# Depthwise convolution of the conformer block: channel blocks re-divided between TensorE and VectorE, with the diagonal-matrix ring, the PSUM banks and the GLU order rearranged around the new division

A Trainium2 kernel in raw Bass, reviewed for correctness before it was run.

## The reference

~~~python
import math
import jax, jax.numpy as jnp
from jax import lax
import numpy as np
D_MODEL = 1024
BATCH = 1
SEQ = 256
DEPTH = 2
N_HEADS = 8
HEAD_DIM = 64
QK_WIDTH = 2 * N_HEADS * HEAD_DIM
V_WIDTH = N_HEADS * 2 * HEAD_DIM
Q_BLOCK = 128
ATTN_SCALE = HEAD_DIM ** -0.5
CONV_WIDTH = 31
D_FF = 3584
N_EXPERTS = 8
TOP_K = 2
PLE_DIM = 256
N_EVEN = (DEPTH + 1) // 2
N_ODD = DEPTH // 2
NORM_EPS = 1e-6
LN_EPS = 1e-5
kernel_name = 'hybrid_diffattn_conformer_moe_ple'
def rms_norm(x, g):
    xf = x.astype(jnp.float32)
    y = xf * lax.rsqrt(jnp.mean(xf * xf, axis=-1, keepdims=True) + NORM_EPS)
    return (y * g.astype(jnp.float32)).astype(x.dtype)
def layer_norm(x, g, b):
    xf = x.astype(jnp.float32)
    mu = jnp.mean(xf, axis=-1, keepdims=True)
    xc = xf - mu
    y = xc * lax.rsqrt(jnp.mean(xc * xc, axis=-1, keepdims=True) + LN_EPS)
    return (y * g.astype(jnp.float32) + b.astype(jnp.float32)).astype(x.dtype)
def diff_attention(h, w_qkv, w_o, g_q, g_k, lam_q1, lam_k1, lam_q2, lam_k2, g_sub, lambda_init):
    B, S, _ = h.shape
    qkv = h @ w_qkv
    q, k, v = jnp.split(qkv, [QK_WIDTH, 2 * QK_WIDTH], axis=-1)
    q = rms_norm(q.reshape(B, S, N_HEADS, 2, HEAD_DIM), g_q)
    k = rms_norm(k.reshape(B, S, N_HEADS, 2, HEAD_DIM), g_k)
    vf = v.reshape(B, S, N_HEADS, 2 * HEAD_DIM).astype(jnp.float32)
    f32 = jnp.float32
    lam = (jnp.exp(jnp.sum(lam_q1.astype(f32) * lam_k1.astype(f32)))
           - jnp.exp(jnp.sum(lam_q2.astype(f32) * lam_k2.astype(f32)))
           + lambda_init)
    n_blocks = S // Q_BLOCK
    q_blocks = q.reshape(B, n_blocks, Q_BLOCK, N_HEADS, 2, HEAD_DIM).transpose(1, 0, 2, 3, 4, 5)
    starts = jnp.arange(n_blocks, dtype=jnp.int32) * Q_BLOCK
    k_pos = jnp.arange(S, dtype=jnp.int32)
    def block(args):
        qi, start = args
        s = jnp.einsum('bqhcd,bkhcd->bhcqk', qi, k,
                       preferred_element_type=jnp.float32) * ATTN_SCALE
        q_pos = start + jnp.arange(Q_BLOCK, dtype=jnp.int32)
        causal = k_pos[None, :] <= q_pos[:, None]
        s = jnp.where(causal, s, -jnp.inf)
        a = jax.nn.softmax(s, axis=-1)
        a = a[:, :, 0] - lam * a[:, :, 1]
        return jnp.einsum('bhqk,bkhe->bqhe', a, vf)
    o = lax.map(block, (q_blocks, starts))
    o = o.transpose(1, 0, 2, 3, 4).reshape(B, S, N_HEADS, 2 * HEAD_DIM)
    o = rms_norm(o, g_sub) * (1.0 - lambda_init)
    return o.reshape(B, S, V_WIDTH).astype(h.dtype) @ w_o
def conformer_conv(h, w_pw1, b_pw1, w_dw, b_dw, ln_g, ln_b, w_pw2, b_pw2):
    u = h @ w_pw1 + b_pw1
    a, g = jnp.split(u, 2, axis=-1)
    u = a * jax.nn.sigmoid(g)
    u = lax.conv_general_dilated(
        u, w_dw[:, None, :].astype(u.dtype), window_strides=(1,),
        padding=[(CONV_WIDTH - 1, 0)],
        dimension_numbers=('NWC', 'WIO', 'NWC'),
        feature_group_count=D_MODEL) + b_dw
    u = jax.nn.silu(layer_norm(u, ln_g, ln_b))
    return u @ w_pw2 + b_pw2
def swiglu(h, w_gate, w_up, w_down):
    return (jax.nn.silu(h @ w_gate) * (h @ w_up)) @ w_down
def moe_swiglu(h, w_router, b_router, w_gate, w_up, w_down):
    logits = (h @ w_router).astype(jnp.float32) + b_router.astype(jnp.float32)
    top_vals, top_idx = lax.top_k(logits, TOP_K)
    top_w = jax.nn.softmax(top_vals, axis=-1)
    gates = jnp.sum(jax.nn.one_hot(top_idx, N_EXPERTS, dtype=jnp.float32)
                    * top_w[..., None], axis=-2).astype(h.dtype)
    out = jnp.zeros_like(h)
    for e in range(N_EXPERTS):
        out = out + gates[..., e:e + 1] * swiglu(h, w_gate[e], w_up[e], w_down[e])
    return out
def _normal(key, shape, scale):
    return jax.random.normal(key, shape, jnp.float32) * scale
def setup_inputs(seed: int = 0) -> dict:
    key = jax.random.key(seed)
    ks = jax.random.split(key, 34)
    D = D_MODEL
    return {
        'x': _normal(ks[0], (BATCH, SEQ, D), 1.0),
        'p': _normal(ks[1], (DEPTH, BATCH, SEQ, PLE_DIM), 1.0),
        'mix_norm_g': 1.0 + _normal(ks[2], (DEPTH, D), 0.02),
        'ffn_norm_g': 1.0 + _normal(ks[3], (DEPTH, D), 0.02),
        'attn_w_qkv': _normal(ks[4], (N_EVEN, D, 2 * QK_WIDTH + V_WIDTH), D ** -0.5),
        'attn_w_o': _normal(ks[5], (N_EVEN, V_WIDTH, D), V_WIDTH ** -0.5),
        'attn_g_q': 1.0 + _normal(ks[6], (N_EVEN, 2, HEAD_DIM), 0.02),
        'attn_g_k': 1.0 + _normal(ks[7], (N_EVEN, 2, HEAD_DIM), 0.02),
        'attn_lam_q1': _normal(ks[8], (N_EVEN, HEAD_DIM), 0.1),
        'attn_lam_k1': _normal(ks[9], (N_EVEN, HEAD_DIM), 0.1),
        'attn_lam_q2': _normal(ks[10], (N_EVEN, HEAD_DIM), 0.1),
        'attn_lam_k2': _normal(ks[11], (N_EVEN, HEAD_DIM), 0.1),
        'attn_g_sub': 1.0 + _normal(ks[12], (N_EVEN, 2 * HEAD_DIM), 0.02),
        'conv_w_pw1': _normal(ks[13], (N_ODD, D, 2 * D), D ** -0.5),
        'conv_b_pw1': _normal(ks[14], (N_ODD, 2 * D), 0.02),
        'conv_w_dw': _normal(ks[15], (N_ODD, CONV_WIDTH, D), CONV_WIDTH ** -0.5),
        'conv_b_dw': _normal(ks[16], (N_ODD, D), 0.02),
        'conv_ln_g': 1.0 + _normal(ks[17], (N_ODD, D), 0.02),
        'conv_ln_b': _normal(ks[18], (N_ODD, D), 0.02),
        'conv_w_pw2': _normal(ks[19], (N_ODD, D, D), D ** -0.5),
        'conv_b_pw2': _normal(ks[20], (N_ODD, D), 0.02),
        'ffn_w_gate': _normal(ks[21], (N_EVEN, D, D_FF), D ** -0.5),
        'ffn_w_up': _normal(ks[22], (N_EVEN, D, D_FF), D ** -0.5),
        'ffn_w_down': _normal(ks[23], (N_EVEN, D_FF, D), D_FF ** -0.5),
        'moe_w_router': _normal(ks[24], (N_ODD, D, N_EXPERTS), D ** -0.5),
        'moe_b_router': _normal(ks[25], (N_ODD, N_EXPERTS), 0.01),
        'moe_w_gate': _normal(ks[26], (N_ODD, N_EXPERTS, D, D_FF), D ** -0.5),
        'moe_w_up': _normal(ks[27], (N_ODD, N_EXPERTS, D, D_FF), D ** -0.5),
        'moe_w_down': _normal(ks[28], (N_ODD, N_EXPERTS, D_FF, D), D_FF ** -0.5),
        'ple_w_proj': _normal(ks[29], (DEPTH, PLE_DIM, D), PLE_DIM ** -0.5),
        'ple_norm_g': 1.0 + _normal(ks[30], (DEPTH, D), 0.02),
        'ple_gate_norm_g': 1.0 + _normal(ks[31], (DEPTH, D), 0.02),
        'ple_w_gate': _normal(ks[32], (DEPTH, D, D), D ** -0.5),
    }
def reference(x, p, mix_norm_g, ffn_norm_g, attn_w_qkv, attn_w_o, attn_g_q, attn_g_k,
              attn_lam_q1, attn_lam_k1, attn_lam_q2, attn_lam_k2, attn_g_sub,
              conv_w_pw1, conv_b_pw1, conv_w_dw, conv_b_dw, conv_ln_g, conv_ln_b,
              conv_w_pw2, conv_b_pw2, ffn_w_gate, ffn_w_up, ffn_w_down,
              moe_w_router, moe_b_router, moe_w_gate, moe_w_up, moe_w_down,
              ple_w_proj, ple_norm_g, ple_gate_norm_g, ple_w_gate):
    for i in range(DEPTH):
        j = i // 2
        h = rms_norm(x, mix_norm_g[i])
        if i % 2 == 0:
            lambda_init = 0.8 - 0.6 * math.exp(-0.3 * i)
            x = x + diff_attention(h, attn_w_qkv[j], attn_w_o[j], attn_g_q[j], attn_g_k[j],
                                   attn_lam_q1[j], attn_lam_k1[j], attn_lam_q2[j],
                                   attn_lam_k2[j], attn_g_sub[j], lambda_init)
        else:
            x = x + conformer_conv(h, conv_w_pw1[j], conv_b_pw1[j], conv_w_dw[j], conv_b_dw[j],
                                   conv_ln_g[j], conv_ln_b[j], conv_w_pw2[j], conv_b_pw2[j])
        h = rms_norm(x, ffn_norm_g[i])
        if i % 2 == 0:
            x = x + swiglu(h, ffn_w_gate[j], ffn_w_up[j], ffn_w_down[j])
        else:
            x = x + moe_swiglu(h, moe_w_router[j], moe_b_router[j],
                               moe_w_gate[j], moe_w_up[j], moe_w_down[j])
        e = rms_norm(p[i] @ ple_w_proj[i], ple_norm_g[i])
        gate = jax.nn.sigmoid(rms_norm(x, ple_gate_norm_g[i]) @ ple_w_gate[i])
        x = x + gate * e
    return x
_drawn_inputs = setup_inputs
def setup_inputs(seed=0):
    import zlib
    import numpy as np
    out = dict(_drawn_inputs(seed))
    spreads = {}
    factors = {'attn_g_q': 3.215,
     'attn_g_k': 2.838,
     'attn_lam_k1': 5.923,
     'attn_lam_q2': 8.0,
     'attn_g_sub': 8.185,
     'conv_b_pw1': 16.524,
     'conv_b_dw': 9.254,
     'conv_ln_b': 18.328,
     'conv_b_pw2': 11.808,
     'moe_b_router': 12.682,
     'ple_norm_g': 46.787,
     'ple_gate_norm_g': 30.373,
     'ffn_norm_g': 4.997,
     'conv_ln_g': 48.831}
    for name, (base, spread) in spreads.items():
        noise = np.random.default_rng([zlib.crc32(name.encode()), seed]).standard_normal(out[name].shape)
        drawn = base * np.exp(spread * noise) if base else spread * noise
        out[name] = __import__('jax').numpy.asarray(drawn.astype(out[name].dtype))
    for name, factor in factors.items():
        out[name] = (out[name] * factor).astype(out[name].dtype)
    return out
~~~

## The kernel before

This version passed the check below.

Parts that the change does not touch are left out, as marked.

~~~python
from contextlib import ExitStack
import concourse.bass as bass
from concourse import mybir
F32 = mybir.dt.float32
F32R = mybir.dt.float32r
I32 = mybir.dt.int32
ACT = mybir.ActivationFunctionType
ALU = mybir.AluOpType
AX = mybir.AxisListType.X
P = 128
CW = 512
UNIT = 2 * CW
N_CONSTS = 12
N_LATE = 6
DVE_BLOCKS = [0, 1, 2, 3, 4]
PE_BLOCKS = [5, 6, 7]
RING = 14
SPLIT = 4
def program(nc, x, p, mix_norm_g, ffn_norm_g, attn_w_qkv, attn_w_o, attn_g_q, attn_g_k,
            attn_lam_q1, attn_lam_k1, attn_lam_q2, attn_lam_k2, attn_g_sub,
            conv_w_pw1, conv_b_pw1, conv_w_dw, conv_b_dw, conv_ln_g, conv_ln_b,
            conv_w_pw2, conv_b_pw2, ffn_w_gate, ffn_w_up, ffn_w_down,
            moe_w_router, moe_b_router, moe_w_gate, moe_w_up, moe_w_down,
            ple_w_proj, ple_norm_g, ple_gate_norm_g, ple_w_gate, out):
    _, S, D = x.shape
    T = S // P
    KT = D // P
    FF = ffn_w_gate.shape[2]
    STEPS = FF // CW
    NE = moe_w_router.shape[2]
    H = attn_w_o.shape[1] // P
    HD = P // 2
    TAPS = conv_w_dw.shape[1]
    NQKV = attn_w_qkv.shape[2] // CW
    NO = D // CW
    MAXFULL = (2 * S) // (P + 1)
    MAXJOBS = NE + 1
    NCOL = MAXJOBS + 1
    LAM0 = 0.2
    assert (T, KT, STEPS, NE, H, NQKV, NO) == (2, 8, 7, 8, 8, 6, 2) and 3 * STEPS * 2 % RING == 0
    EPS, LN_EPS = 1e-6, 1e-5
    NEG = -1e30
    U_QKV = 0
    U_WO = U_QKV + 4 * NQKV
    U_FFN = U_WO + 4 * NO
    JOB = 3 * STEPS * 4
    U_PROJ0 = U_FFN + JOB - 4
    U_GATE0 = U_FFN + JOB + 2
    U_PW1 = U_GATE0 + 4 * NO
    U_PW2 = U_PW1 + 16
    U_MOE = U_PW2 + 4 * NO
    U_PROJ1 = U_MOE
    U_GATE1 = U_PROJ1 + 2
    U_END = U_GATE1 + 4 * NO
# ... lines 55 to 57 left out
    with ExitStack() as ctx:
        def sb(name, shape, dt=F32, to=ctx):
            return to.enter_context(nc.sbuf_tensor(name, shape, dt))
        def sem(name):
            return ctx.enter_context(nc.semaphore(name))
# ... lines 63 to 65 left out
        xres = sb("residual", [P, T, D])
        ident = sb("identity", [P, P])
        iota = sb("iota", [P, P])
        upper = sb("strict_upper", [P, P])
        ones = sb("ones", [P, P])
        vecs = sb("column_vectors", [P, 96])
        taps = sb("conv_taps", [P, TAPS * KT])
        mask = sb("causal_mask", [P, P])
        small = sb("small", [P, 160])
# ... lines 75 to 80 left out
        def overlay(*specs):
            with ExitStack() as phase:
                return [sb(name, shape, dt, phase) for name, shape, dt in specs]
        hhi, = overlay(("h_rows_hi", [P, T, D], F32R))
        xn = sb("normed", [P, T, D])
        ahi, alo = overlay(("act_hi", [P, KT, S], F32R), ("act_lo", [P, KT, S], F32R))
        prob, amix, amixT, ident_r, mask_r = overlay(("prob", [P, 3, 2, 3 * P], F32), ("mixed_prob", [P, 2, 3 * P], F32),
                                    ("mixed_prob_T", [P, 2, 3 * P], F32),
                                    ("identity_r", [P, P], F32R), ("mask_r", [P, P], F32R))
        xehi, xelo, hlo = overlay(("job_act_hi", [P, KT, P], F32R), ("job_act_lo", [P, KT, P], F32R),
                                  ("h_rows_lo", [P, T, D], F32R))
        sb("act_region", [P, 2 * KT * S])
        v_sb, qT, kT, lamv = overlay(("values", [P, T, D], F32), ("q_T", [P, H, S], F32),
                                     ("k_T", [P, H, S], F32), ("lambda_vectors", [P, 4, HD], F32))
        sg, hid, hThi, hTlo, ysb, sel, selg, selT = overlay(
            ("silu_gate", [P, T, CW], F32), ("hidden", [P, T, CW], F32),
            ("hidden_T_hi", [P, T, CW], F32R), ("hidden_T_lo", [P, T, CW], F32R),
            ("expert_out", [P, D], F32), ("one_hot", [P, T, P], F32R),
            ("one_hot_gated", [P, T, P], F32), ("one_hot_gated_T", [P, S], F32))
        hrow, = overlay(("h_rows", [P, T, D], F32))
        cT, cy, csq = overlay(("conv_in_T", [P, KT, TAPS - 1 + S], F32), ("conv_out_T", [P, KT, S], F32),
                              ("conv_square", [P, KT, S], F32))
        emb, _, sgm, gbc, pThi, pTlo = overlay(
            ("embedding", [P, T, D], F32), ("beside_hidden_T", [P, D], F32), ("gate_sigmoid", [P, T, CW], F32),
            ("norm_row", [P, D], F32), ("p_T_hi", [P, 2, S], F32R), ("p_T_lo", [P, 2, S], F32R))
        _, pnat = overlay(("before_p_rows", [P, 3 * D], F32), ("p_rows", [P, T, 2 * P], F32))
        sb("stage_region", [P, KT * (TAPS - 1 + S) + 2 * KT * S])
        diag = csq[:, :, :].rearrange("p k (a n) -> p (k a) n", n=P)
        NDIAG = 2 * KT
        ps = ctx.enter_context(nc.psum_tensor("psum", [P, 8, CW], F32))
        eps, lneps = small[:, 0:1], small[:, 1:2]
        ssum, std, rstd = small[:, 2:4], small[:, 4:6], small[:, 6:8]
        ssq = small[:, 142:146]
        hsq, hstd, hrstd = small[:, 8:24], small[:, 24:40], small[:, 40:56]
        neglam, lamsum, lamexp = small[:, 56:57], small[:, 57:59], small[:, 59:61]
        gsub = small[:, 61:62]
        mx, nmx = small[:, 64:68], small[:, 68:80]
        psum_e, pinv = small[:, 80:92], small[:, 92:96]
        logits = small[:, 96:112].rearrange("p (t e) -> p t e", t=T)
        V_MIX, V_FFN, V_PLEG, V_BPW1, V_BDW, V_LNG, V_LNB, V_GQ, V_GK, V_GSUB = \
            0, 16, 32, 48, 64, 72, 80, 88, 89, 90
        NV = 91
        TAPROWS = TAPS * KT // 2
        stage_v = kT[0:NV, 0, 0:P]
        stage_t = [kT[0:TAPROWS, 1, 0:P], kT[0:TAPROWS, 2, 0:P]]
        piece_in = [sem(f"piece_in{i}") for i in range(RING)]
        hi_done = sem("hi_done")
        lo_done = sem("lo_done")
        unit_used = sem("unit_used")
        consts_in = sem("consts_in")
        late_in = sem("late_in")
        x_in = sem("x_in")
        p_in = sem("p_in")
# ... lines 134 to 234 left out
        class Order:
            def __init__(self, eng, s):
                self.eng, self.s, self.n = eng, s, 0
            def add(self, ins):
                ins.then_inc(self.s, 1)
                self.n += 1
                return self.n
            def wait(self, n):
                self.eng.wait_ge(self.s, n)
            def step(self, ins):
                self.wait(self.add(ins))
        def raw(u):
            return ring[:, (u // 2) % RING, (u % 2) * UNIT:(u % 2 + 1) * UNIT]
        block = ctx.enter_context(nc.Block())
        @block.sync
        def _(sp):
            def load(piece, src, j, kt=4):
                slot = piece % RING
                if piece >= RING:
                    sp.wait_ge(lo_done, after(2 * (piece - RING) + 2, JOB, j))
                dst = ring[:, slot, :].rearrange("p (t n) -> p t n", t=kt)
                sp.dma_start(dst, src).then_inc(piece_in[slot], 16)
            def columns(first, w, chunk, j=None):
                for k in range(2):
                    load(first + k, w[k * 4 * P:(k + 1) * 4 * P, chunk * CW:(chunk + 1) * CW]
                         .rearrange("(t p) n -> p t n", p=P), j)
            def feed_forward(first, wg, wu, wd, j=None, proj=None):
                def rows(at, s):
                    for half in range(2):
                        load(at + half, wd[s * CW:(s + 1) * CW, half * CW:(half + 1) * CW]
# ... lines 265 to 312 left out
        def _(pool):
            pool.memset(ident[:, :], 0.0).then_inc(pool_seq, 1)
            pool.memset(mask[:, :], 0.0).then_inc(pool_seq, 1)
            pool.memset(ones[:, :], 1.0).then_inc(pool_seq, 1)
            pool.wait_ge(pool_seq, 3)
            pool.affine_select(out=ident[:, :], in_=ident[:, :], compare_op=ALU.not_equal, fill=1.0,
# ... lines 319 to 325 left out
            for i, src in enumerate((attn_lam_q1, attn_lam_k1, attn_lam_q2, attn_lam_k2)):
                pool.dma_start(lamv[:, i, :], src.broadcast_to([P, HD])).then_inc(late_in, 16)
            pool.dma_start(wr[:, :, :], moe_w_router[0].rearrange("(t p) e -> p t e", p=P)).then_inc(late_in, 16)
            pool.dma_start(rbias[:, :], moe_b_router.broadcast_to([P, NE])).then_inc(late_in, 16)
# ... lines 330 to 341 left out
        def _(pe):
            def wait_unit(u, j):
                pe.wait_ge(lo_done, after(u + 1, JOB, j))
            def three(dst, ahi_, alo_, bhi_, blo_, first, last, **kw):
                pe.matmul(dst, ahi_, bhi_, start=first, stop=False, **kw)
                pe.matmul(dst, ahi_, blo_, start=False, stop=False, **kw)
                return pe.matmul(dst, alo_, bhi_, start=False, stop=last, **kw)
            def linear_unit(u, i, banks, tiles, j=None, ah=ahi, al=alo):
# ... lines 350 to 358 left out
                last.then_inc(unit_used, 1)
            def transpose_half(src, half, banks=4):
                for b in range(2):
                    bank = banks + 2 * half + b
# ... lines 363 to 437 left out
            pe.transpose(ps[:, 0, 2 * P:2 * P + TAPROWS], stage_t[1],
                         ident[0:TAPROWS, 0:TAPROWS]).then_inc(vecsT_ready, 1)
            pe.wait_ge(vecs_done, 1)
            pe.wait_ge(xn_done, 2)
# ... lines 442 to 503 left out
            def p_transpose(i, bank):
                pe.wait_ge(p_in, 32 * (i + 1))
                for k in range(2):
                    for t in range(T):
                        last = pe.transpose(ps[:, bank, k * S + t * P:k * S + (t + 1) * P],
                                            pnat[:, t, k * P:(k + 1) * P], ident[:, :])
                last.then_inc(pT_ready, 1)
            def p_project(u, j, i):
                pe.wait_ge(pTlo_done, i + 1)
                for k in range(2):
                    wait_unit(u + k, j)
                    s = (u + k) % SPLIT
                    for t in range(T):
                        if j is None and k == 0 and t == 1:
                            pe.wait_ge(hTlo_done, STEPS)
                        for half in range(2):
# ... lines 520 to 544 left out
            for c in range(4):
                pe.wait_ge(chunk_free, C_PW1 + c - 1)
                for i in range(4):
                    u = U_PW1 + 4 * c + i
                    if c == 0:
                        pe.wait_ge(alo_done, 16 + i + 1)
                    wait_unit(u, None)
                    for k in range(2):
                        kt = 2 * i + k
                        for b in range(4):
                            cols = slice(k * CW + b * P, k * CW + (b + 1) * P)
                            bank, at = 2 * (c % 2) + b // 2, (b % 2) * S
                            last = three(ps[:, bank, at:at + S], whi[:, u % SPLIT, cols],
                                         wlo[:, u % SPLIT, cols], ahi[:, kt, :], alo[:, kt, :],
                                         kt == 0 and b % 2 == 0, kt == KT - 1, skip_group_check=True)
                    last.then_inc(unit_used, 1)
                    if c == 0 and i == 1:
                        x_transpose(3, 1)
                if c == 0:
                    pe.wait_ge(rdiag_done, 1)
                    for t in range(T):
                        last = pe.matmul(ps[:, 4, t * P:(t + 1) * P], ones[:, :],
                                         xn[:, 0, S + t * P:S + (t + 1) * P], start=True, stop=True)
                    last.then_inc(rbc_ready, 1)
            n = 0
            pe.wait_ge(glu_done, 2)
            for ch in PE_BLOCKS:
                for k in range(TAPS):
                    pe.wait_ge(diag_done, n + 1)
                    pe.matmul(ps[:, ch - 1, 0:S], diag[:, n % NDIAG, :], cT[:, ch, k:k + S],
                              start=k == 0, stop=k == TAPS - 1).then_inc(diag_used, 1)
                    n += 1
            for n, ch in enumerate(DVE_BLOCKS[:4] + PE_BLOCKS + DVE_BLOCKS[4:]):
                if ch in PE_BLOCKS:
                    pe.wait_ge(convp_done, PE_BLOCKS.index(ch) + 1)
                else:
                    pe.wait_ge(conv_done, DVE_BLOCKS.index(ch) + 1)
                last = pe.matmul(ps[:, 7, 0:S], ones[:, :], cy[:, ch, :], start=n == 0, stop=n == KT - 1)
            last.then_inc(mean_ready, 1)
            for b in range(KT):
                pe.wait_ge(csq_done, b // 4 + 1)
                last = pe.matmul(ps[:, 3, 0:S], ones[:, :], csq[:, b, :], start=b == 0, stop=b == KT - 1)
            last.then_inc(var_ready, 1)
            linear(U_PW2, C_PW2, NO, 5, update=4)
            x_transpose(4, 1)
            for t in range(T):
                rows = slice(t * P, (t + 1) * P)
                for kt in range(KT):
                    pe.wait_ge(alo_done, 24 + kt // 2 + 1)
                    for a in (ahi, alo):
                        last = pe.matmul(ps[:, 0, 2 * t * NE:2 * (t + 1) * NE], a[:, kt, rows], wr2[:, kt, :],
                                         start=kt == 0 and a is ahi, stop=kt == KT - 1 and a is alo)
            last.then_inc(log_ready, 1)
            pe.wait_ge(rm_done, 1)
            m = small[:, 112:128].rearrange("p (t e) -> p t e", t=T)
            pe.matmul(ps[:, 1, 0:NE], upper[:, :], m[:, 0, :], start=True, stop=True)
            pe.matmul(ps[:, 1, NE:2 * NE], ones[:, :], m[:, 0, :], start=True, stop=False)
            pe.matmul(ps[:, 1, NE:2 * NE], upper[:, :], m[:, 1, :], start=False, stop=True)
            pe.matmul(ps[:, 1, 2 * NE:3 * NE], ones[:, :], m[:, 0, :], start=True, stop=False)
            pe.matmul(ps[:, 1, 2 * NE:3 * NE], ones[:, :], m[:, 1, :], start=False,
                      stop=True).then_inc(cnt_ready, 1)
            def gather(bank):
# ... lines 607 to 621 left out
            with pe.Fori(0, small_jobs) as j:
                def side(place):
                    if place == 2:
                        for t in range(T):
                            last = pe.transpose(ps[:, 3, t * P:(t + 1) * P], selg[:, t, :], ident[:, :])
                        last.then_inc(selT_ready, 1)
                    if place == STEPS:
# ... lines 629 to 663 left out
        def _(act):
            def split_hi(u, j):
                act.wait_ge(piece_in[(u // 2) % RING],
                            after(16 * (u // 2 // RING + 1), 16 * (JOB // 2 // RING), j))
                if u >= SPLIT:
                    act.wait_ge(unit_used, after(u - SPLIT + 1, JOB, j))
                act.activation(whi[:, u % SPLIT, :], raw(u), ACT.Copy).then_inc(hi_done, 1)
            split = Splitter(split_hi)
            own = Order(act, act_seq)
# ... lines 673 to 678 left out
            for at, src in ((V_GQ, attn_g_q), (V_GK, attn_g_k)):
                act.dma_start(kT[at:at + 1, 0, 0:P], src.rearrange("l c n -> l (c n)")).then_inc(consts_in, 16)
            act.dma_start(kT[V_GSUB:V_GSUB + 1, 0, 0:P], attn_g_sub).then_inc(consts_in, 16)
            def square_half(r, half):
# ... lines 683 to 686 left out
            def root(r):
                act.wait_ge(sum_done, r)
                act.activation(std, ssum, ACT.Sqrt, bias=eps, scale=1.0 / D).then_inc(std_done, 1)
            def hi_half(tp, half, gain, banks=4):
                for b in range(2):
# ... lines 692 to 696 left out
                    ins.then_inc(ahi_done, 1)
            def vec(at):
                return lambda kt: vecs[:, at + kt:at + kt + 1]
            act.wait_ge(x_in, 16 * T)
            act.activation(xn[:, 0, :], xres[:, 0, :], ACT.Square, accum_out=ssum[:, 0:1]).then_inc(first_a, 1)
            act.wait_ge(first_a, 1)
            act.wait_ge(first_d, 1)
            act.activation(std, ssum, ACT.Sqrt, bias=eps, scale=1.0 / D).then_inc(first_std, 1)
            act.wait_ge(vecs_done, 1)
            for half in range(2):
# ... lines 707 to 715 left out
            for c in range(NQKV):
                q = U_QKV + 4 * c + 3
                pair = ps[:, 2 * (c % 2):2 * (c % 2) + 2, :]
                if c < 4:
                    split.to(q + 4)
                    act.wait_ge(unit_used, q + 1)
                    if c:
                        act.wait_ge(qk_ssq, c)
                    act.activation(xn[:, :, CW:D], pair, ACT.Square).then_inc(qk_sq, 1)
                    act.wait_ge(qk_ssq, c + 1)
                    act.activation(hstd, hsq, ACT.Sqrt, bias=eps, scale=1.0 / HD).then_inc(qk_std, 1)
                    split.to(q + 6)
                    qk_transposed(c)
                else:
                    split.to(q + 4)
                    act.wait_ge(unit_used, q + 1)
                    act.activation(v_sb[:, :, (c - 4) * CW:(c - 3) * CW], pair, ACT.Copy).then_inc(v_done, 1)
            act.activation(ident_r[:, :], ident[:, :], ACT.Copy)
            act.activation(mask_r[:, :], mask[:, :], ACT.Copy).then_inc(mask_r_done, 1)
            act.wait_ge(late_in, 16 * N_LATE)
            act.activation(wr2[:, :, 0:NE], wr[:, :, :], ACT.Copy).then_inc(wr_done, 1)
            act.wait_ge(lam_part, 1)
            act.activation(lamexp, lamsum, ACT.Exp).then_inc(lam_part, 1)
# ... lines 739 to 750 left out
            def head_out(h):
                act.wait_ge(o_ready, h + 1)
                for t in range(T):
                    n = own.add(act.activation(xn[:, t, h * P:(h + 1) * P], ps[:, 6 + h % 2, t * P:(t + 1) * P],
                                               ACT.Square, accum_out=hsq[:, t * H + h:t * H + h + 1]))
                own.wait(n)
                act.activation(xn[:, :, h * P:(h + 1) * P],
                               ps[:, 6 + h % 2, 0:S].rearrange("p (t n) -> p t n", t=T),
                               ACT.Copy).then_inc(o_done, 1)
            split.to(U_WO + 4)
            exps(0)
            for h in range(H):
# ... lines 763 to 765 left out
                if h >= 2:
                    act.wait_ge(o_ready, h - 1)
                act.activation(amixT[:, h % 2, :], ps[:, 4 + h % 2, 0:3 * P], ACT.Copy).then_inc(amT_done, 1)
                if h:
                    head_out(h - 1)
            head_out(H - 1)
            act.activation(hstd, hsq, ACT.Sqrt, bias=eps, scale=1.0 / P).then_inc(on_step, 1)
            for half in range(2):
                hi_half(4, half, lambda kt: gsub)
            def feed_forward(u0, n0, tiles, j, side):
                u, up = u0, 2 // (3 - tiles)
                def hidden_hi(n):
                    act.wait_ge(hT_ready, after(n, STEPS, j))
                    act.activation(hThi[:, 0:tiles, :], ps[:, up:up + tiles, :], ACT.Copy).then_inc(hThi_done, 1)
                for s in range(STEPS):
                    n = n0 + s
# ... lines 782 to 790 left out
                    else:
                        for t in range(tiles):
                            ins = act.activation(sg[:, t, :], ps[:, t, :], ACT.Silu, scale=rstd[:, t:t + 1])
                    ins.then_inc(silu_done, 1)
                    side(s, u + 4)
                    u += 12 if s else 8
                side(STEPS, u)
                split.to(u + 4)
                hidden_hi(n0 + STEPS)
                return u
            q = U_WO + 7
            split.to(q + 2)
# ... lines 803 to 809 left out
            act.activation(pThi[:, :, :], ps[:, 4, :].rearrange("p (k n) -> p k n", k=2),
                           ACT.Copy).then_inc(pThi_done, 1)
            root(1)
            act.wait_ge(rstd_done, 1)
            feed_forward(U_FFN, 0, T, None, lambda place, u: None)
            def embed_root(i, u_proj, j):
# ... lines 816 to 819 left out
                own.step(ins)
                act.activation(hstd[:, 0:2], hsq[:, 0:2], ACT.Sqrt, bias=eps, scale=1.0 / D).then_inc(e_std, 1)
            def gate_sigmoid(i, c, q, j):
                act.wait_ge(unit_used, after(q + 1, JOB, j))
                if c:
                    act.wait_ge(chunk_free, (C_GATE1 if i else C_GATE0) + 1)
                for t in range(T):
                    ins = act.activation(sgm[:, t, :], ps[:, 4 + 2 * c + t, :], ACT.Sigmoid, scale=rstd[:, t:t + 1])
                ins.then_inc(sgm_done, 1)
            split.to(U_PROJ0 + 5)
# ... lines 830 to 833 left out
            hi_half(12, 0, vec(V_PLEG))
            split.to(q + 4)
            square_half(2, 1)
            split.to(q + 6)
            hi_half(12, 1, vec(V_PLEG))
            root(2)
            act.wait_ge(rstd_done, 2)
            q = U_GATE0 + 3
            split.to(q + 4)
            gate_sigmoid(0, 0, q, None)
            split.to(q + 6)
            square_half(3, 0)
            hi_half(16, 0, vec(V_MIX + KT))
            q += 4
            split.to(q + 4)
            gate_sigmoid(0, 1, q, None)
            split.to(q + 5)
            square_half(3, 1)
            split.to(q + 6)
            hi_half(16, 1, vec(V_MIX + KT))
            root(3)
            split.to(q + 8)
            act.wait_ge(rbc_ready, 1)
            act.activation(xn[:, 1, S:2 * S], ps[:, 4, 0:S], ACT.Copy).then_inc(rbc_done, 1)
            for cc in range(2):
                q = U_PW1 + 8 * cc + 7
                split.to(q + 4)
                act.wait_ge(glu_in, cc + 1)
                for b in range(4):
                    ch = 4 * cc + b
                    ins = act.activation(csq[:, b, :], csq[:, b, :], ACT.Sigmoid,
                                         bias=vecs[:, V_BPW1 + KT + ch:V_BPW1 + KT + ch + 1])
                ins.then_inc(glu_sig, 1)
            def conv_out(i):
                ch = PE_BLOCKS[i]
                act.wait_ge(diag_used, TAPS * (i + 1))
                act.activation(cy[:, ch, :], ps[:, ch - 1, 0:S], ACT.Identity,
                               bias=vecs[:, V_BDW + ch:V_BDW + ch + 1]).then_inc(convp_done, 1)
            split.to(U_PW2 + 4)
            act.wait_ge(glu_done, 2)
            n = 0
            for i, ch in enumerate(PE_BLOCKS):
                for k in range(TAPS):
                    if n >= NDIAG:
                        act.wait_ge(diag_used, n - NDIAG + 1)
                    act.activation(diag[:, n % NDIAG, :], ident[:, :], ACT.Copy,
                                   scale=taps[:, k * KT + ch:k * KT + ch + 1]).then_inc(diag_done, 1)
                    n += 1
                    if i and k == 4:
                        conv_out(i - 1)
            conv_out(len(PE_BLOCKS) - 1)
            act.wait_ge(mean_ready, 1)
            act.activation(xn[:, 0, 0:S], ps[:, 7, 0:S], ACT.Copy, scale=1.0 / D).then_inc(mean_done, 1)
            for b in range(2):
                act.wait_ge(cent_done, b + 1)
                act.activation(csq[:, 4 * b:4 * b + 4, :], cy[:, 4 * b:4 * b + 4, :],
                               ACT.Square).then_inc(csq_done, 1)
            act.wait_ge(var_ready, 1)
            act.activation(xn[:, 0, CW:CW + S], ps[:, 3, 0:S], ACT.Sqrt, bias=lneps,
                           scale=1.0 / D).then_inc(cstd_done, 1)
            for b in range(KT):
                act.wait_ge(cn_done, b // 2 + 1)
                act.activation(csq[:, b, :], cy[:, b, :], ACT.Silu, bias=vecs[:, V_LNB + b:V_LNB + b + 1],
                               scale=vecs[:, V_LNG + b:V_LNG + b + 1]).then_inc(cs_done, 1)
                if b % 2:
                    act.wait_ge(cs_done, b + 1)
                    act.activation(ahi[:, b - 1:b + 1, :], csq[:, b - 1:b + 1, :], ACT.Copy).then_inc(ahi_done, 1)
            q = U_PW2 + 7
            split.to(q + 2)
            square_half(4, 0)
            hi_half(20, 0, vec(V_FFN + KT))
            split.to(q + 4)
            square_half(4, 1)
            hi_half(20, 1, vec(V_FFN + KT))
            root(4)
            for t in range(T):
                act.wait_ge(hf_done, t + 1)
                act.activation(hhi[:, t, :], hrow[:, t, :], ACT.Copy).then_inc(hhi_done, 1)
            act.wait_ge(r_step, 1)
            act.activation(small[:, 140:142], small[:, 138:140], ACT.Exp).then_inc(r_step, 1)
            def gather_hi(n, j):
                for b in range(2):
                    act.wait_ge(xe_ready, after(n + b + 1, 2, j))
                    act.activation(xehi[:, 4 * b:4 * b + 4, :],
                                   ps[:, 2 + b, :].rearrange("p (k n) -> p k n", k=4),
                                   ACT.Copy).then_inc(xehi_done, 1)
            gather_hi(0, None)
            split.to(U_MOE + 4)
            act.wait_ge(tab_done, 1)
            small_jobs, jobs = job_counts(act)
            with act.Fori(0, small_jobs) as j:
                def side(place, u):
                    if place == 2:
                        split.to(u + 8)
                        act.wait_ge(selT_ready, j + 1)
                        act.activation(selT[:, :], ps[:, 3, 0:S], ACT.Copy).then_inc(selT_done, 1)
                split.j, split.next = j, U_MOE + 4
                u = feed_forward(U_MOE, STEPS, 1, j, side)
                gather_hi(2, j)
                for half in range(2):
                    split.to(u + 6 + half)
                    act.wait_ge(unit_used, after(u + 2 * half + 2, JOB, j))
                    act.activation(ysb[:, half * CW:(half + 1) * CW], ps[:, 4 + 2 * half, :],
                                   ACT.Copy).then_inc(y_done, 1)
                split.to(U_MOE + JOB + 4)
            for half in range(2):
# ... lines 940 to 947 left out
            act.activation(pThi[:, :, :], ps[:, 0, :].rearrange("p (k n) -> p k n", k=2),
                           ACT.Copy).then_inc(pThi_done, 1)
            for half in range(2):
                square_half(5, half)
# ... lines 952 to 961 left out
        def _(dve):
# ... lines 963 to 992 left out
            def add_half(half, q, banks, r):
# ... lines 994 to 996 left out
                dve.wait_ge(x_half, 2 * (r - 1) + half + 1)
            def vec(at):
                return lambda kt: vecs[:, at + kt:at + kt + 1]
            dve.memset(eps, EPS)
# ... lines 1001 to 1062 left out
            for h in range(H):
# ... lines 1064 to 1072 left out
                for t in range(T):
                    n = own.add(dve.tensor_scalar(amix[:, b, parts[t]], prob[:, b3, 0, parts[t]],
                                                  pinv[:, 2 * t:2 * t + 1], None, ALU.mult))
                own.wait(n)
                for t in range(T):
                    ins = dve.scalar_tensor_tensor(amix[:, b, parts[t]], prob[:, b3, 1, parts[t]],
# ... lines 1079 to 1148 left out
            def embed_norm(i):
                dve.wait_ge(e_std, i + 1)
                own.step(dve.reciprocal(hrstd[:, 0:2], hstd[:, 0:2]))
                for t in range(T):
                    n = own.add(dve.scalar_tensor_tensor(
                        emb[:, t, :], ps[:, 2 * t:2 * t + 2, :].rearrange("p b n -> p (b n)"),
                        hrstd[:, t:t + 1], gbc[:, :], ALU.mult, ALU.mult))
                own.wait(n)
                dve.sem_inc(e_done, 1)
            def gated_add(i, c, r):
# ... lines 1159 to 1192 left out
            for t in range(T):
                n = own.add(dve.tensor_scalar(xn[:, 0, S + t * P:S + (t + 1) * P], ident[:, :], rstd[:, t:t + 1],
                                              None, ALU.mult))
            own.wait(n)
            dve.sem_inc(rdiag_done, 1)
            own.step(dve.memset(cT[:, :, 0:TAPS - 1], 0.0))
            def glu_scale(cc):
                dve.wait_ge(unit_used, U_PW1 + 8 * cc + 8)
                rbc = xn[:, 1:2, S:2 * S].broadcast_to([P, 4, S])
                dve.tensor_tensor(csq[:, 0:4, :], ps[:, 2:4, :].rearrange("p b (a n) -> p (b a) n", n=S), rbc,
                                  ALU.mult).then_inc(glu_in, 1)
                own.step(dve.tensor_tensor(csq[:, 4:8, :], ps[:, 0:2, :].rearrange("p b (a n) -> p (b a) n", n=S),
                                           rbc, ALU.mult))
                dve.wait_ge(glu_in, cc + 1)
                dve.sem_inc(chunk_free, 2)
            def glu(cc):
                dve.wait_ge(glu_sig, cc + 1)
                for b in range(4):
                    ch = 4 * cc + b
                    n = own.add(dve.scalar_tensor_tensor(
                        cT[:, ch, TAPS - 1:TAPS - 1 + S], csq[:, 4 + b, :],
                        vecs[:, V_BPW1 + ch:V_BPW1 + ch + 1], csq[:, b, :], ALU.add, ALU.mult))
                own.wait(n)
                dve.sem_inc(glu_done, 1)
            q = U_PW1 + 7
            split.to(q + 4)
            dve.wait_ge(rbc_done, 1)
            glu_scale(0)
            glu(0)
            for blocks in (DVE_BLOCKS[:4], DVE_BLOCKS[4:]):
                first = blocks[0] == 0
                last_of = {}
                for k in range(TAPS):
                    if first and k < 5:
                        split.to(q + 5 + k)
                    if first and k == 9:
                        glu_scale(1)
                    if first and k == 11:
                        glu(1)
                    if first and 12 <= k < 16:
                        split.to(q + 9 + k - 11)
                    for ch in blocks:
                        src, w = cT[:, ch, k:k + S], taps[:, k * KT + ch:k * KT + ch + 1]
                        if k == 0:
                            last_of[ch] = own.add(dve.tensor_scalar(
                                cy[:, ch, :], src, w, vecs[:, V_BDW + ch:V_BDW + ch + 1], ALU.mult, ALU.add))
                            continue
                        own.wait(last_of[ch])
                        ins = dve.scalar_tensor_tensor(cy[:, ch, :], src, w, cy[:, ch, :], ALU.mult, ALU.add)
                        if k < TAPS - 1:
                            last_of[ch] = own.add(ins)
                        else:
                            ins.then_inc(conv_done, 1)
            dve.wait_ge(mean_done, 1)
            for b in range(2):
                dve.tensor_tensor(cy[:, 4 * b:4 * b + 4, :], cy[:, 4 * b:4 * b + 4, :],
                                  xn[:, 0:1, 0:S].broadcast_to([P, 4, S]), ALU.subtract).then_inc(cent_done, 1)
            dve.wait_ge(cstd_done, 1)
            own.step(dve.reciprocal(xn[:, 1, 0:S], xn[:, 0, CW:CW + S]))
            for b in range(4):
                dve.tensor_tensor(cy[:, 2 * b:2 * b + 2, :], cy[:, 2 * b:2 * b + 2, :],
                                  xn[:, 1:2, 0:S].broadcast_to([P, 2, S]), ALU.mult).then_inc(cn_done, 1)
            for b in range(4):
                dve.wait_ge(ahi_done, 20 + b + 1)
                dve.tensor_tensor(alo[:, 2 * b:2 * b + 2, :], csq[:, 2 * b:2 * b + 2, :],
                                  ahi[:, 2 * b:2 * b + 2, :].bitcast(F32), ALU.subtract).then_inc(alo_done, 1)
            dve.wait_ge(b_in, 16)
            for t in range(T):
                row4 = xres[:, t, :].rearrange("p (a n) -> p a n", a=4)
                n = own.add(dve.tensor_tensor(row4, row4, cT[:, 0:4, 0:2 * P], ALU.add))
            own.wait(n)
            q = U_PW2 + 3
            split.to(q + 4)
            add_half(0, q, 0, 4)
            dve.sem_inc(chunk_free, 1)
            square_half(4, 0)
            q += 4
# ... lines 1270 to 1290 left out
            for part in range(2):
                for t in range(T):
                    at = (2 * t + part) * NE
                    n = own.add(dve.scalar_tensor_tensor(logits[:, t, :], ps[:, 0, at:at + NE], rstd[:, t:t + 1],
                                                         logits[:, t, :] if part else rbias[:, :],
                                                         ALU.mult, ALU.add))
                own.wait(n)
            def top(src, mval, hot):
                own.step(dve.reduce_max(mval, src, AX))
                own.step(dve.tensor_tensor(cand, src, row(mval), ALU.is_equal))
                own.step(dve.tensor_tensor(cand, cand, back, ALU.mult))
                own.step(dve.reduce_max(g12[:, 0:2], cand, AX))
# ... lines 1303 to 1321 left out
            FAR = 10000.0
# ... lines 1323 to 1358 left out
            NJ = NCOL - 1
# ... lines 1360 to 1368 left out
            for i, (v, _) in enumerate(rows_of):
                n = own.add(dve.tensor_tensor(grid(1 + i), hot, by_expert(v), ALU.mult))
            own.wait(n)
            for i, (_, dst) in enumerate(rows_of):
                n = own.add(dve.reduce_sum(dst, grid(1 + i), AX))
            own.wait(n)
            for t in range(T):
                own.step(dve.tensor_scalar(rest, pos8[:, t, 0:1], -float(P), None, ALU.add))
# ... lines 1377 to 1442 left out
INPUTS = ["x", "p", "mix_norm_g", "ffn_norm_g", "attn_w_qkv", "attn_w_o", "attn_g_q", "attn_g_k",
# ... lines 1444 to 1448 left out
def kernel(**inputs):
# ... lines 1450 to 1454 left out
    for name in INPUTS:
        a = np.ascontiguousarray(inputs[name])
        arrays[f"in_{name}"] = a
        args.append(nc.dram_tensor(f"in_{name}", a.shape, mybir.dt.from_np(a.dtype), kind="ExternalInput").ap())
    args.append(nc.dram_tensor("out", inputs["x"].shape, F32, kind="ExternalOutput").ap())
# ... lines 1460 to 1463 left out
~~~

## The change

The change balances the 31-tap convolution by giving TensorE channel blocks 0 to 3 and VectorE blocks 4 to 7. TensorE can start as soon as the first GLU half is written, instead of waiting for both. The scaled-identity matrices move from `csq` into an eight-slot ring in the upper halves of the two `xn` rows, so ScalarE can build them while `csq` still serves the GLU. The four convolution accumulators take PSUM banks 4 to 7, and the layer-norm mean moves to bank 0.

~~~diff
--- before.py
+++ after.py
@@ -11,10 +11,10 @@
 CW = 512
 UNIT = 2 * CW
 N_CONSTS = 12
 N_LATE = 6
-DVE_BLOCKS = [0, 1, 2, 3, 4]
-PE_BLOCKS = [5, 6, 7]
+PE_BLOCKS = [0, 1, 2, 3]
+DVE_BLOCKS = [4, 5, 6, 7]
 RING = 14
 SPLIT = 4
 def program(nc, x, p, mix_norm_g, ffn_norm_g, attn_w_qkv, attn_w_o, attn_g_q, attn_g_k,
             attn_lam_q1, attn_lam_k1, attn_lam_q2, attn_lam_k2, attn_g_sub,
@@ -104,10 +104,12 @@
             ("embedding", [P, T, D], F32), ("beside_hidden_T", [P, D], F32), ("gate_sigmoid", [P, T, CW], F32),
             ("norm_row", [P, D], F32), ("p_T_hi", [P, 2, S], F32R), ("p_T_lo", [P, 2, S], F32R))
         _, pnat = overlay(("before_p_rows", [P, 3 * D], F32), ("p_rows", [P, T, 2 * P], F32))
         sb("stage_region", [P, KT * (TAPS - 1 + S) + 2 * KT * S])
-        diag = csq[:, :, :].rearrange("p k (a n) -> p (k a) n", n=P)
-        NDIAG = 2 * KT
+        NDIAG = 8
+        def diag(n):
+            at = CW + n % 4 * P
+            return xn[:, n % NDIAG // 4, at:at + P]
         ps = ctx.enter_context(nc.psum_tensor("psum", [P, 8, CW], F32))
         eps, lneps = small[:, 0:1], small[:, 1:2]
         ssum, std, rstd = small[:, 2:4], small[:, 4:6], small[:, 6:8]
         ssq = small[:, 142:146]
@@ -566,21 +568,21 @@
                         last = pe.matmul(ps[:, 4, t * P:(t + 1) * P], ones[:, :],
                                          xn[:, 0, S + t * P:S + (t + 1) * P], start=True, stop=True)
                     last.then_inc(rbc_ready, 1)
             n = 0
-            pe.wait_ge(glu_done, 2)
+            pe.wait_ge(glu_done, 1)
             for ch in PE_BLOCKS:
                 for k in range(TAPS):
                     pe.wait_ge(diag_done, n + 1)
-                    pe.matmul(ps[:, ch - 1, 0:S], diag[:, n % NDIAG, :], cT[:, ch, k:k + S],
+                    pe.matmul(ps[:, 4 + ch, 0:S], diag(n), cT[:, ch, k:k + S],
                               start=k == 0, stop=k == TAPS - 1).then_inc(diag_used, 1)
                     n += 1
-            for n, ch in enumerate(DVE_BLOCKS[:4] + PE_BLOCKS + DVE_BLOCKS[4:]):
+            for n, ch in enumerate(PE_BLOCKS + DVE_BLOCKS):
                 if ch in PE_BLOCKS:
                     pe.wait_ge(convp_done, PE_BLOCKS.index(ch) + 1)
                 else:
                     pe.wait_ge(conv_done, DVE_BLOCKS.index(ch) + 1)
-                last = pe.matmul(ps[:, 7, 0:S], ones[:, :], cy[:, ch, :], start=n == 0, stop=n == KT - 1)
+                last = pe.matmul(ps[:, 0, 0:S], ones[:, :], cy[:, ch, :], start=n == 0, stop=n == KT - 1)
             last.then_inc(mean_ready, 1)
             for b in range(KT):
                 pe.wait_ge(csq_done, b // 4 + 1)
                 last = pe.matmul(ps[:, 3, 0:S], ones[:, :], csq[:, b, :], start=b == 0, stop=b == KT - 1)
@@ -854,37 +856,40 @@
             root(3)
             split.to(q + 8)
             act.wait_ge(rbc_ready, 1)
             act.activation(xn[:, 1, S:2 * S], ps[:, 4, 0:S], ACT.Copy).then_inc(rbc_done, 1)
-            for cc in range(2):
-                q = U_PW1 + 8 * cc + 7
-                split.to(q + 4)
+            def sigmoids(cc):
                 act.wait_ge(glu_in, cc + 1)
                 for b in range(4):
                     ch = 4 * cc + b
                     ins = act.activation(csq[:, b, :], csq[:, b, :], ACT.Sigmoid,
                                          bias=vecs[:, V_BPW1 + KT + ch:V_BPW1 + KT + ch + 1])
                 ins.then_inc(glu_sig, 1)
+            def diagonals(first, n):
+                for m in range(first, n):
+                    i, k = m // TAPS, m % TAPS
+                    if m >= NDIAG:
+                        act.wait_ge(diag_used, m - NDIAG + 1)
+                    at = k * KT + PE_BLOCKS[i]
+                    act.activation(diag(m), ident[:, :], ACT.Copy, scale=taps[:, at:at + 1]).then_inc(diag_done, 1)
+                    if i and k == 4:
+                        conv_out(i - 1)
             def conv_out(i):
                 ch = PE_BLOCKS[i]
                 act.wait_ge(diag_used, TAPS * (i + 1))
-                act.activation(cy[:, ch, :], ps[:, ch - 1, 0:S], ACT.Identity,
+                act.activation(cy[:, ch, :], ps[:, 4 + ch, 0:S], ACT.Identity,
                                bias=vecs[:, V_BDW + ch:V_BDW + ch + 1]).then_inc(convp_done, 1)
+            split.to(U_PW1 + 7 + 4)
+            sigmoids(0)
+            diagonals(0, NDIAG)
+            split.to(U_PW1 + 15 + 4)
+            diagonals(NDIAG, NDIAG + 4)
+            sigmoids(1)
             split.to(U_PW2 + 4)
-            act.wait_ge(glu_done, 2)
-            n = 0
-            for i, ch in enumerate(PE_BLOCKS):
-                for k in range(TAPS):
-                    if n >= NDIAG:
-                        act.wait_ge(diag_used, n - NDIAG + 1)
-                    act.activation(diag[:, n % NDIAG, :], ident[:, :], ACT.Copy,
-                                   scale=taps[:, k * KT + ch:k * KT + ch + 1]).then_inc(diag_done, 1)
-                    n += 1
-                    if i and k == 4:
-                        conv_out(i - 1)
+            diagonals(NDIAG + 4, TAPS * len(PE_BLOCKS))
             conv_out(len(PE_BLOCKS) - 1)
             act.wait_ge(mean_ready, 1)
-            act.activation(xn[:, 0, 0:S], ps[:, 7, 0:S], ACT.Copy, scale=1.0 / D).then_inc(mean_done, 1)
+            act.activation(xn[:, 0, 0:S], ps[:, 0, 0:S], ACT.Copy, scale=1.0 / D).then_inc(mean_done, 1)
             for b in range(2):
                 act.wait_ge(cent_done, b + 1)
                 act.activation(csq[:, 4 * b:4 * b + 4, :], cy[:, 4 * b:4 * b + 4, :],
                                ACT.Square).then_inc(csq_done, 1)
@@ -1213,37 +1218,30 @@
                         cT[:, ch, TAPS - 1:TAPS - 1 + S], csq[:, 4 + b, :],
                         vecs[:, V_BPW1 + ch:V_BPW1 + ch + 1], csq[:, b, :], ALU.add, ALU.mult))
                 own.wait(n)
                 dve.sem_inc(glu_done, 1)
-            q = U_PW1 + 7
-            split.to(q + 4)
+            split.to(U_PW1 + 7 + 4)
             dve.wait_ge(rbc_done, 1)
             glu_scale(0)
             glu(0)
-            for blocks in (DVE_BLOCKS[:4], DVE_BLOCKS[4:]):
-                first = blocks[0] == 0
-                last_of = {}
-                for k in range(TAPS):
-                    if first and k < 5:
-                        split.to(q + 5 + k)
-                    if first and k == 9:
-                        glu_scale(1)
-                    if first and k == 11:
-                        glu(1)
-                    if first and 12 <= k < 16:
-                        split.to(q + 9 + k - 11)
-                    for ch in blocks:
-                        src, w = cT[:, ch, k:k + S], taps[:, k * KT + ch:k * KT + ch + 1]
-                        if k == 0:
-                            last_of[ch] = own.add(dve.tensor_scalar(
-                                cy[:, ch, :], src, w, vecs[:, V_BDW + ch:V_BDW + ch + 1], ALU.mult, ALU.add))
-                            continue
-                        own.wait(last_of[ch])
-                        ins = dve.scalar_tensor_tensor(cy[:, ch, :], src, w, cy[:, ch, :], ALU.mult, ALU.add)
-                        if k < TAPS - 1:
-                            last_of[ch] = own.add(ins)
-                        else:
-                            ins.then_inc(conv_done, 1)
+            split.to(U_PW1 + 15 + 4)
+            glu_scale(1)
+            split.to(U_PW2 + 4)
+            glu(1)
+            last_of = {}
+            for k in range(TAPS):
+                for ch in DVE_BLOCKS:
+                    src, w = cT[:, ch, k:k + S], taps[:, k * KT + ch:k * KT + ch + 1]
+                    if k == 0:
+                        last_of[ch] = own.add(dve.tensor_scalar(
+                            cy[:, ch, :], src, w, vecs[:, V_BDW + ch:V_BDW + ch + 1], ALU.mult, ALU.add))
+                        continue
+                    own.wait(last_of[ch])
+                    ins = dve.scalar_tensor_tensor(cy[:, ch, :], src, w, cy[:, ch, :], ALU.mult, ALU.add)
+                    if k < TAPS - 1:
+                        last_of[ch] = own.add(ins)
+                    else:
+                        ins.then_inc(conv_done, 1)
             dve.wait_ge(mean_done, 1)
             for b in range(2):
                 dve.tensor_tensor(cy[:, 4 * b:4 * b + 4, :], cy[:, 4 * b:4 * b + 4, :],
                                   xn[:, 0:1, 0:S].broadcast_to([P, 4, S]), ALU.subtract).then_inc(cent_done, 1)
~~~

## The check

The check is the build for the chip, then a run in the instruction-level simulator with its race detector on. The run must end, and the outputs must be finite and agree with the reference within bounds. The ways it can end:

A. it passes
B. a data race: two accesses to the same memory (SBUF, PSUM or DRAM) that nothing orders, a PSUM bank conflict among them
C. a semaphore race: a wait that different increments can meet, or an increment or clear that is not ordered with a wait and can change what the wait sees
D. deadlock or hang: instructions wait on each other for ever, whether the build finds the cycle, the simulator stops, or the run times out
E. NaN or inf turns up in an output or on the way
F. wrong values: finite, but they differ from the reference by more than the check allows
G. a read of memory that was never written or still holds another tile's data, or an access out of bounds
H. the build refuses the kernel: no space, an operand or instruction that the hardware rules do not allow, or a check of the builder such as low-precision accumulation
I. the chip stops the program with an error

## The review, before the run

**Diagonal ring in `xn`.** `diag(n)` covers columns 512–1023 of rows 0 and 1. The `rdiag` data is in row 0, columns 256–511. The broadcast rstd is in row 1, columns 256–511. Neither overlaps the ring.
- The earlier squares in these columns appear closed by `root(3)`, which waits on `sum_done`.
- Reuse is guarded by `act.wait_ge(diag_used, m - NDIAG + 1)`, so matmul m-8 has finished. Reads are guarded by `pe.wait_ge(diag_done, n + 1)`. There are 124 increments on each side.
- The later write `xn[:, 0, CW:CW + S]` reuses slots 0 and 1 only after `mean_ready` and `var_ready`. Safe.

**Convolution input.** PE reads `cT` blocks 0–3 after `pe.wait_ge(glu_done, 1)`. `glu(0)` writes exactly those blocks, and the padding memset is stepped before it. `glu(1)` writes blocks 4–7, which are disjoint. Safe.

**`csq`.** It no longer holds diagonals. `glu_scale(1)` overwrites it after the `own.wait(n)` in `glu(0)`, and `sigmoids(1)` waits for `glu_in` 2. Safe.

**Banks 4–7.** Bank 4 held the rstd broadcast, and ACT's read reaches PE through `rbc_done`, `glu_scale(0)` and `glu_done`. Banks 5–7 held transposed x, whose readers are closed by `alo_done` 20. `conv_out` reads bank 4+ch after `diag_used` reaches 31(i+1). Safe.

**Progress.** `split.to` is exclusive.
- ACT builds eight diagonals without waiting, then splits through U_PW1+18, which needs unit U_PW1+14 used.
- DVE has already freed chunks 2 and 3 and makes the matching low parts.
- Diagonals 8–11 need only four convolution matmuls.
- `sigmoids(1)` needs `glu_scale(1)`, which needs PW1 complete.
- Both engines reach U_PW2+4 in a compatible order. No cycle found.

**Counts.** `convp_done` reaches 4 and `conv_done` reaches 4, and the visible waits match.

**Bank 0, the mean.** This place deserves the least trust. PW1 chunk 2 leaves its result in banks 0 and 1. `glu_scale(1)` reads banks 2 and 3 in a first instruction that carries `.then_inc(glu_in, 1)`. Only then does a second instruction read `ps[:, 0:2, :]`. That second read is published by its own-step wait and `dve.sem_inc(chunk_free, 2)`.

The new writer is `pe.matmul(ps[:, 0, 0:S], ones[:, :], cy[:, ch, :], start=n == 0, ...)`. For n = 0 it waits only for `convp_done` 1. Its possible paths back to DVE include:
- `glu_done` 1, which precedes `glu_scale(1)`.
- PW1's `lo_done` waits, which concern splits made before `glu_scale(1)`.
- PW1's `chunk_free` waits, the last being C_PW1+2, met by `glu_scale(0)`.
- ACT's `glu_in` 2 through `sigmoids(1)`, `diag_done` and `convp_done`, which covers the first instruction of `glu_scale(1)` but not the second.
- ACT's `piece_in` waits, whose loads depend on low parts 28 units earlier.

None covers the read of banks 0 and 1. The waits on `conv_done` would cover it, but the new order `PE_BLOCKS + DVE_BLOCKS` puts them at n = 4 to 7, after four matmuls have written bank 0. The old code had `glu_done` 2 and used bank 7 for the mean.

In time, 124 matmuls lie between, so the values would probably survive. A happens-before detector still sees a PE write against an unordered DVE read. The Trainium skill's "PSUM — Partial Sum Buffer" asks for semaphore guards by bank and quadrant, and this pair has none.

**A second doubt, in omitted code.** The pw2 bias lands in `cT[:, 0:4, 0:2*P]`, tracked by `b_in`. Blocks 0–3 are now read by PE rather than DVE. If that DMA waits on `conv_done`, it no longer covers those reads. If it waits on the mean, it does.

**Numerics and shapes.** The diagonals are still F32 [P, P], each accumulation group has its own bank, and all 31 taps and the bias are applied once per block. PW2's reuse of bank 0 is ordered by `mean_done`, `cent_done` and `csq_done`.

A 0.20, B 0.68, C 0.02, D 0.04, E 0.01, F 0.02, G 0.01, H 0.02, I 0.00

Forecast: B

## The result

The version failed with a data race.

~~~text
PsumBankConflict: PSUM bank conflict (core 0): PE WRITE(psum) and the earlier DVE READ(psum) both use PSUM bank 0, partitions 0-31, and nothing orders them: the earlier instruction is DVE instruction #355 and engine PE is only synchronized with DVE instructions through #354. Two engines may not access one 2048-byte PSUM bank within the same 32-partition quadrant at the same time, reads included and whether or not their bytes overlap (here partitions 0-127 on DVE and 0-127 on PE): the bank is one single-ported RAM per partition and the hardware does not arbitrate. On trn2 the NEFF runs to completion and NRT reports TRAINIUM_NC_ERROR_TYPE_PSUM_COLLISION (NRT_EXEC_COMPLETED_WITH_ERR, code 1004), a colliding read can return corrupted data and a colliding Activation or DVE write is mostly dropped; measured for every pairing of a PE write, an Activation read or write and a DVE read or write in one block, clean across quadrants and across banks. Order the two with a semaphore wait, or put them on different banks. (neuron-cc's scheduler fences such pairs, in a pass concourse does not run; Tile serializes the accesses to each PSUM bank.)
Prior Instruction I-8971 : DVE TensorTensor out=[dt.float32@conv_square_set+1024:[[2048, 128], [1, 1024]]] in=[dt.float32@psum_set:[[4096, 128], [1, 1024]], dt.float32@normed_set+1280:[[2048, 128], [0, 4], [1, 256]]] op=AluOpType.mult  update:S[dve_seq]++1
Current Instruction I-3339 :  PE Matmult wait:S[convp_done]>=1 out=[dt.float32@psum_set:[[4096, 128], [1, 256]]] in=[dt.float32@conv_out_T_set:[[2048, 128], [1, 256]], dt.float32@ones_set:[[128, 128], [1, 128]]] start_tensor_calc=True stop_tensor_calc=False tile_size=(128, 128) tile_position=(0, 0) 
~~~

## The repair

A later version passed the same check. Against the failing version:

~~~diff
--- before.py
+++ after.py
@@ -570,18 +570,19 @@
                     last.then_inc(rbc_ready, 1)
             n = 0
             pe.wait_ge(glu_done, 1)
             for ch in PE_BLOCKS:
                 for k in range(TAPS):
                     pe.wait_ge(diag_done, n + 1)
                     pe.matmul(ps[:, 4 + ch, 0:S], diag(n), cT[:, ch, k:k + S],
                               start=k == 0, stop=k == TAPS - 1).then_inc(diag_used, 1)
                     n += 1
+            pe.wait_ge(glu_done, 2)
             for n, ch in enumerate(PE_BLOCKS + DVE_BLOCKS):
                 if ch in PE_BLOCKS:
                     pe.wait_ge(convp_done, PE_BLOCKS.index(ch) + 1)
                 else:
                     pe.wait_ge(conv_done, DVE_BLOCKS.index(ch) + 1)
                 last = pe.matmul(ps[:, 0, 0:S], ones[:, :], cy[:, ch, :], start=n == 0, stop=n == KT - 1)
             last.then_inc(mean_ready, 1)
             for b in range(KT):
                 pe.wait_ge(csq_done, b // 4 + 1)
~~~

## Why

The fault is that the mean reduction moved into a PSUM bank whose last reader it was not ordered behind.

**The two accesses.** The second instruction of `glu_scale(1)` multiplies `ps[:, 0:2, :]` by the broadcast `rbc` into `csq[:, 4:8, :]`, so it reads banks 0 and 1. The tool's prior instruction matches: its output is at `conv_square_set+1024`, which is 4 × 256. Its second input is at `normed_set+1280`, which is row 1 (1024) plus S (256). It updates `dve_seq`, as `own.step` does.

`glu_scale(0)` issues the same text. That call is ordered before `glu_done` reaches 1, which PE awaits, so the conflicting call is `glu_scale(1)`.

The current instruction has `wait:S[convp_done]>=1`, writes 256 columns at the start of bank 0, and has `ones` and `conv_out_T_set` as inputs. It is n = 0 of the mean loop, `pe.matmul(ps[:, 0, 0:S], ones[:, :], cy[:, ch, :], ...)`.

**What PE knows at that point.**
- `pe.wait_ge(glu_done, 1)` covers DVE only up to the end of `glu(0)`.
- `convp_done` 1 comes from `conv_out(0)`. It sits in `diagonals(NDIAG + 4, ...)`, at m = 35, after `sigmoids(1)`.
- `sigmoids(1)` waits for `glu_in` 2, which the first instruction of `glu_scale(1)` raises. The read of banks 0 and 1 follows that instruction and does not raise `glu_in`.

So the chain ends one DVE instruction too early. The message says this: the reader is #355 and PE is synchronized through #354. That #354 is the first `glu_scale(1)` instruction is inferred from this chain.

The `conv_done` waits would cover the read, because VectorE's convolution follows `glu(1)`. In `PE_BLOCKS + DVE_BLOCKS` they come only at n = 4 to 7, after four matmuls have used bank 0.

**Why the earlier version was clean.** PE awaited `glu_done` 2 before any convolution matmul, and the mean used bank 7. The change lowered that wait to 1 and moved the mean to bank 0. Lowering it is sound for the convolution input, since blocks 0–3 of `cT` come from `glu(0)`. The old wait would also have covered the bank 0 read, and nothing replaced it in that role.

**The repair.** One line does it: `pe.wait_ge(glu_done, 2)` before the mean loop. `glu_done` reaches 2 after `glu(1)`, which comes after the `own.step` of the second `glu_scale(1)` instruction has waited for that instruction. Every mean matmul is then ordered behind the read of bank 0.

This cures the race; it does not merely silence the check. The early start of the convolution is kept, since `pe.wait_ge(glu_done, 1)` still stands in front of it. No cycle arises, because `glu(1)` needs nothing from the mean, and the run passed.

The diagonal ring in `xn`, the accumulators in banks 4–7 and the split order are unchanged in the repaired version, so they have no part in the failure. The same holds for the bias load into `cT` that `b_in` tracks.

Putting `DVE_BLOCKS` first in the mean loop should also order bank 0 (not run). The evidence does not show which omitted line orders the bias load behind PE's reads of `cT`. It shows only that the detector accepted it.

## On a chip

The collision is real by rule: the Trainium skill's "PSUM — Partial Sum Buffer" says TensorE and VectorE on one bank and quadrant at once raise `PSUM_COLLISION` (status 1004), and the read can return wrong data. An overlap in time is unlikely here, because after `sigmoids(1)` ScalarE still builds 112 diagonals, some 33 to 43 µs by the activation timings in "ScalarE: Activation LUTs", while the DVE read follows its predecessor with no wait between them. So it is a latent fault that timing would probably hide rather than one that would show on each run; no chip run is shown.

## The review in hindsight

The review named the letter, the bank and both instructions. The deciding step was to list paths from PE's n = 0 wait back to DVE and ask which instruction each one covers. That gave "which covers the first instruction of `glu_scale(1)` but not the second", and this fits the tool's #354 against #355.

It also noticed that the `conv_done` waits would have closed the gap but come only at n = 4 to 7. It kept apart survival in time and ordering by semaphore, so the 124 matmuls it counted in between did not persuade it that the pair was safe.

The second doubt, on the bias load into `cT[:, 0:4, 0:2*P]`, was left open because its wait is in omitted code. The repaired version passed without touching it, so the check found no fault there. The ring, the accumulator banks and the split order were judged safe, and the passing run bears this out.

## What to carry to other kernels

When a change weakens a wait or moves a result to another PSUM bank, list the last readers and writers of that bank and check that the new writer's wait covers each of them. A semaphore raised by the first of two instructions says nothing about the second, even when the second follows at once on the same engine. A wait that looks too strong for its stated purpose may also be ordering a later reuse, so find what else it covers before lowering it. A long stretch of work between two accesses does not order them.
